# A change to a kernel

A Trainium2 kernel in raw Bass. Each change is traced through the code before it is run; then its result is given, and at the end why.

## The inputs

From the reference program:

~~~python
D_MODEL = 1024
BATCH = 1
SEQ = 256
DEPTH = 2
HG_HEADS = 4
HG_DK = 128
HG_DV = 128
HG_F = HG_HEADS * HG_DK
HG_V = HG_HEADS * HG_DV
HG_CHUNK = 64
SB_HEADS = 8
SB_DH = 64
SB_W = SB_HEADS * SB_DH
SB_BLOCK = 128
PEER_HEADS = 8
PEER_NKEYS = 128
PEER_N = PEER_NKEYS * PEER_NKEYS
PEER_DKEY = 128
PEER_TOPK = 16
PEER_TOK_BLOCK = 16
DN_ALPHA = (2.0 * DEPTH) ** 0.25
DN_BETA = (8.0 * DEPTH) ** -0.25
LN_EPS = 1e-5
RMS_EPS = 1e-6
IN_SIZES = (HG_F, HG_F, HG_V, HG_V, SB_W, SB_W, SB_W, D_MODEL, D_MODEL)
IN_WIDTH = sum(IN_SIZES)
IN_SPLITS = tuple(int(s) for s in np.cumsum(IN_SIZES)[:-1])
GRID_W = 64
CTX_LEN = 256
N_MIXERS = 2
N_HEADS = 16
N_KV_HEADS = 4
HEAD_DIM = D_MODEL // N_HEADS
GROUP = N_HEADS // N_KV_HEADS
Q_DIM = N_HEADS * HEAD_DIM
KV_DIM = N_KV_HEADS * HEAD_DIM
WINDOW = 128
BLOCK = 128
ROPE_THETA = 10000.0
ROPE_QUARTER = HEAD_DIM // 4
CONV_WIDTH = 3
D_FF = 2816
N_MOD = 9
NEG_INF = -1e30
HALF_STEP = 0.5
_drawn_inputs = setup_inputs
def setup_inputs(seed=0):
    out = dict(first_inputs(seed))
    for name, value in second_inputs(seed + 1).items():
        if name != "x":
            out[name + "_2"] = value
    return out
def setup_inputs(seed=0):
    import zlib
    import numpy as np
    out = dict(_drawn_inputs(seed))
    spreads = {}
    factors = {'b_ada': 4.563, 'lb_logits': 8.0, 'hg_norm_g': 32.316, 'attn_sink_2': 8.0}
    for name, (base, spread) in spreads.items():
        noise = np.random.default_rng([zlib.crc32(name.encode()), seed]).standard_normal(out[name].shape)
        drawn = base * np.exp(spread * noise) if base else spread * noise
        out[name] = jnp.asarray(drawn.astype(out[name].dtype))
    for name, factor in factors.items():
        out[name] = (out[name] * factor).astype(out[name].dtype)
    return out
~~~

## The kernel

This version passes the check below. Parts that the changes do not touch are left out, as marked.

~~~python
import math
from contextlib import ExitStack
import numpy as np
import concourse.bass as bass
from concourse import mybir
F32 = mybir.dt.float32
U32 = mybir.dt.uint32
F32R = mybir.dt.float32r
ALU = mybir.AluOpType
ACT = mybir.ActivationFunctionType
AX_X = mybir.AxisListType.X
P = 128
D = 1024
KC = D // P
SEQ = 256
TT = SEQ // P
# ... lines 17 to 20 left out
HG_HEADS = 4
SB_HEADS = 8
SB_DH = 64
PEER_HEADS = 8
TOPK = 16
# ... lines 26 to 35 left out
QUARTER = 1024
# ... lines 37 to 43 stand in the diff
V_C, V_C2, V_CCTX, V_BADA = 0, 8, 16, 24
V_BMOD = 0
# ... lines 46 to 49 left out
class Signal:
    def __init__(self, sem):
        self.sem = sem
        self.base = 0
    def at(self, k):
        return self.base + k
class Steps:
    def __init__(self, eng, count):
        self.eng, self.count, self.n = eng, count, count.base
    def tick(self, ins):
        ins.then_inc(self.count.sem, 1)
        self.n += 1
        self.count.base = self.n
    def wait(self):
        self.eng.wait_ge(self.count.sem, self.n)
    def link(self, ins):
        self.tick(ins)
        self.wait()
    def loop(self, turns, per_turn, body):
        start = self.n
        with self.eng.Fori(0, turns) as i:
            self.n = start + i * per_turn
            body(i)
        self.n = self.count.base = start + turns * per_turn
# ... lines 74 to 96 left out
    def __init__(self, name, n, chunks, cols, source, split, first, index, last, run, off):
        self.name, self.n, self.each, self.cols, self.last = name, n, chunks, cols, last
        self.source, self.split, self.first, self.index = source, split, first, index
        self.run, self.off = run, off
# ... lines 101 to 111 left out
    def __init__(self, order, landed_before):
        self.order, self.landed_before, self.tiles = order, landed_before, 0
class WeightStream:
    SLOTS = 4
    def __init__(self, raw, hi, lo, whole, landed, hi_made, lo_made, used, whole_used):
        self.raw, self.hi, self.lo, self.whole = raw, hi, lo, whole
        self.landed, self.hi_made, self.lo_made = landed, hi_made, lo_made
        self.used, self.whole_used = used, whole_used
        self.groups = []
        self.now = 0
        self.order = []
        self.held_by = []
        self.latest = [None] * self.SLOTS
        self.issued = 0
    def add(self, name, n, chunks, cols, source, split=True, last=None, deep=False):
        first = len(self.order)
# ... lines 128 to 152 left out
    def group(self, after=0):
        at = self.now + after
# ... lines 155 to 171 left out
        at = g.starts(t, 2 * half)
        cols = slice((c0 - at) * g.cols, (c1 - at) * g.cols)
# ... lines 174 to 178 left out
        slot, _ = g.place(t, j, turn)
# ... lines 180 to 228 left out
        before = self.groups[self.groups.index(g) - 1]
# ... lines 230 to 241 left out
        g, t, slot, _ = tile
# ... lines 243 to 268 left out
        first, step = cols.start // 512, cols.step // 512
# ... lines 270 to 280 left out
        unit, at = 2 * t + c0 // 4, c0 % 4
# ... lines 282 to 287 left out
def _build(nc, ctx, a, out):
    def sb(name, shape, dt=F32):
        return ctx.enter_context(nc.sbuf_tensor(name, shape, dt))
    def signal(name):
        return Signal(ctx.enter_context(nc.semaphore(name)))
# ... lines 293 to 299 left out
    y_tok = sb("y_tok", [P, TT, D])
# ... lines 301 to 303 left out
    columns_in = sb("columns", [P, COLUMNS])
    vcol = columns_in[:, 0:4 * P].rearrange("p (g n) -> p g n", g=4)
# ... lines 306 to 315 stand in the diff
    scol = sb("scol", [P, KC])
    bcol = sb("bcol", [P, KC])
# ... lines 318 to 321 left out
    rows = sb("rows", [P, 3, D])
    context_kT = sb("context_kT", [P, 4, SEQ])
    context_v = sb("context_v", [P, TT, NKV * HD])
    ps = ctx.enter_context(nc.psum_tensor("ps", [P, 4, 1024], F32))
    arena, parts, side, first_home = None, None, None, None
# ... lines 327 to 329 left out
    def begin_parts(name, size, dt=F32R, side_size=0):
        nonlocal parts, side, first_home
        inner.close()
        side, first_home = None, None
        if side_size:
            side = inner.enter_context(nc.sbuf_tensor(f"side_{name}", [P, side_size], F32))
# ... lines 336 to 338 left out
        if size:
            parts = inner.enter_context(nc.sbuf_tensor(f"parts_{name}", [P, size], dt))
    def begin_stretch(name, arena_size, parts_size, side_size=0):
        nonlocal arena
        inner.close()
        outer.close()
        arena = outer.enter_context(nc.sbuf_tensor(f"arena_{name}", [P, arena_size], F32))
        begin_parts(name, parts_size, F32R, side_size)
    def carve(*shapes, of=None):
        whole = arena if of is None else of
        at, out_ = 0, []
# ... lines 350 to 364 left out
    unit_free = [signal(f"unit_free_{u}") for u in range(2)]
    vec_step = signal("vec_step")
# ... lines 367 to 370 left out
    late_loaded = signal("late_loaded")
    stored = signal("stored")
    pe_done = signal("pe_done")
    vec_ready = signal("vec_ready")
    act_ready = signal("act_ready")
# ... lines 376 to 380 left out
    cols_ready = signal("cols_ready")
# ... lines 382 to 388 left out
    sb_scored = signal("stick_scores_made")
# ... lines 390 to 396 stand in the diff
    keys_copied = signal("keys_copied")
# ... lines 398 to 451 left out
    weights = WeightStream(raw, w_hi, w_lo, w_whole, halves_landed, hi_made, lo_made, used, whole_used)
# ... lines 453 to 489 left out
        at = MOD_BESIDE * l
# ... lines 491 to 509 left out
    with nc.Block(no_gpsimd_drain=True) as block:
# ... lines 511 to 517 left out
        def _(act):
            act.wait_ge(columns_loaded.sem, 16)
            act.wait_ge(vec_ready.sem, vec_ready.at(1))
# ... lines 521 to 523 left out
        @block.vector
# ... lines 525 to 530 stand in the diff
            v.link(dve.tensor_tensor(lbcol[:, 1, 0, :], vcol[:, 3, V_LB:V_LB + 4],
                                     vcol[:, 3, V_LB + 4:V_LB + 8], ALU.subtract))
            for u in range(2):
                dve.memset(stat[:, u:u + 1], 0.0).then_inc(unit_free[u].sem, 1)
# ... lines 535 to 583 left out
    def project_features(pe, t, bank, x_parts, j=None, turn=None, arrive=None, chunk_arrives=None):
# ... lines 585 to 637 left out
    def project_tokens(pe, t, place, x_parts, arrive=None, chunk_arrives=None):
# ... lines 639 to 679 left out
    def strip_products(pe, unit, start, part, chunks, columns=cond, opens=True):
        for c in range(chunks):
            k = start + c
            at = STRIP * (k % STRIPS)
            mm = pe.matmul(ps[at:at + STRIP, unit, 0:512], columns[:, k, :], part[:, c, :],
                           start=opens and k < STRIPS, stop=k >= KC - STRIPS,
                           skip_group_check=True)
        return mm
    def ada_modulation(l):
        n = ADA_FIRST
        dst, bias = adacol[:, l, :], vcol[:, 0, V_BADA + 48 * l:V_BADA + 48 * (l + 1)]
# ... lines 691 to 693 left out
        with nc.Block(no_gpsimd_drain=True) as block:
# ... lines 695 to 701 stand in the diff
            @block.tensor
# ... lines 703 to 751 left out
    def first_features(scale, shift, full):
        def register(block):
# ... lines 754 to 767 left out
            def _(dve):
# ... lines 769 to 771 left out
                for pair in range(KC // 2):
# ... lines 773 to 775 left out
                    dve.tensor_tensor(hT_lo[:, at, :], full[:, at, :], hT_hi[:, at, :].bitcast(F32),
                                      ALU.subtract).then_inc(pair_split.sem, 1)
# ... lines 778 to 789 left out
    def piece_of(chunk):
        return next(n for n, at in enumerate(PIECES) if chunk < at.stop)
# ... lines 792 to 798 stand in the diff
        with nc.Block(no_gpsimd_drain=True) as block:
            fetching(block, experts, heads)
            @block.tensor
            def _(pe):
                for t in range(TT):
# ... lines 804 to 807 left out
                    mm.then_inc(pe_done.sem, 1)
            @block.scalar
            def _(act):
                s_ = Steps(act, act_step)
# ... lines 812 to 827 left out
            def _(dve):
                dve.scalar_tensor_tensor(out=scol[:], in0=scale, scalar=1.0, in1=gain,
                                         op0=ALU.add, op1=ALU.mult).then_inc(cols_ready.sem, 1)
# ... lines 831 to 833 left out
                dve.reciprocal(stat[:, 4:6], stat[:, 2:4]).then_inc(vec_ready.sem, 1)
# ... lines 835 to 841 left out
    def broadcast_row(pe, column, unit):
        for c in range(KC):
# ... lines 844 to 854 stand in the diff
                sp.wait_ge(pair_split.sem, pair_split.base)
            beside.load_first(sp, w("w_ada", l))
# ... lines 857 to 870 left out
        def _(act):
            for t in range(n):
                split_ahead(act=act, tile=(t, t % 2, t // 2))
                if t == 1:
                    product_wait(act, t)
                    act.activation(sg.rearrange("p h t -> p (h t)"), ps[:, t % 2, :], ACT.Sigmoid)
                    act.activation(km.rearrange("p h t -> p (h t)"), ps[:, t % 2, :],
                                   ACT.Sigmoid, scale=-1.0).then_inc(unit_free[t % 2].sem, 1)
# ... lines 879 to 883 left out
                elif t == 5:
# ... lines 885 to 890 stand in the diff
                unit_wait(dve, 1, 1)
# ... lines 892 to 894 left out
                for h in range(HG_HEADS):
# ... lines 896 to 909 stand in the diff
                    scale_gates()
                if t == 4:
                    dve.wait_ge(forget_logged.sem, forget_logged.at(1))
# ... lines 913 to 926 stand in the diff
                    dve.tensor_copy(dst, ps[:, t % 2, :]).then_inc(unit_free[t % 2].sem, 1)
# ... lines 928 to 932 left out
# ... lines 933 to 947 stand in the diff
                    at = slice(64 * n, 64 * n + 64)
# ... lines 949 to 965 stand in the diff
            if g:
                pe.wait_ge(sb_kept.sem, sb_kept.at(g))
            for n in range(2):
                h = 2 * g + n
                dst = self.summed[64 * n:64 * n + 64, :]
                pe.matmul(dst, self.vb[:, 0, h * 64:(h + 1) * 64], self.S[:, n, 0:SEQ],
                          start=True, stop=False, skip_group_check=True)
# ... lines 973 to 998 stand in the diff
            v.link(dve.tensor_copy(hi, self.summed))
# ... lines 1000 to 1012 stand in the diff
            act.activation(g, ps[:, (t + 1) % 2, :], ACT.Sigmoid).then_inc(unit_free[(t + 1) % 2].sem, 1)
# ... lines 1014 to 1019 stand in the diff
                beside.feed(sp)
            @block.tensor
            def _(pe):
                issued = [0]
# ... lines 1024 to 1060 stand in the diff
                        b = h * TT + t
                        dst = ps[:, 1, t * 512 + h * P:t * 512 + (h + 1) * P]
                        mm = pe.matmul(dst, scores[:, b * P:(b + 1) * P], ia[:, t, h * P:(h + 1) * P],
                                       start=True, stop=(t == 0))
                        if t == 1:
# ... lines 1066 to 1072 stand in the diff
                    for h in range(HG_HEADS):
# ... lines 1074 to 1076 left out
                    mm.then_inc(pe_done.sem, 1)
                if pair == 3:
                    pe.wait_ge(sb_kept.sem, sb_kept.at(stick.GROUPS))
                    beside.turn_rows(pe)
# ... lines 1081 to 1097 stand in the diff
            @block.vector
            def _(dve):
# ... lines 1100 to 1153 stand in the diff
                dve.wait_ge(outputs_kept.sem, outputs_kept.at(1))
# ... lines 1155 to 1157 left out
                dve.tensor_scalar(stat[:, 0:8], stat[:, 0:8], 1.0 / P, RMS_EPS, ALU.mult, ALU.add) \
                   .then_inc(vec_ready.sem, 1)
                v.link(dve.tensor_tensor(o_flat, o_flat, ga.rearrange("p t n -> p (t n)"), ALU.mult))
                dve.wait_ge(act_ready.sem, act_ready.at(2 + NL))
                v.link(dve.reciprocal(stat[:, 16:24], stat[:, 8:16]))
                o_heads = o_flat.rearrange("p (b e) -> p b e", e=P)
# ... lines 1164 to 1170 stand in the diff
                        gain = vcol[:, 3, V_HGG + 4 * l + h:V_HGG + 4 * l + h + 1]
                        src = ps[:, 0, h * SEQ:(h + 1) * SEQ]
# ... lines 1173 to 1179 left out
                    if part == 0:
                        v.wait()
# ... lines 1182 to 1306 left out
        for signal_ in (merged, merged_rounded, merged_split):
# ... lines 1308 to 1423 left out
        for signal_ in (pair_turned, pair_modulated, pair_split):
# ... lines 1425 to 1430 left out
        first = at + (2 * l + k) * KC
# ... lines 1432 to 1502 left out
        def __init__(self, conditions, targets):
            self.conditions, self.targets = conditions, targets
            self.tiles = sum(n for n, _, _, _ in targets)
            self.wide = side[:, 0:2 * STRIP * KC].rearrange("p (c n) -> p c n", c=KC)
            self.row = side[:, 2 * STRIP * KC:2 * STRIP * KC + 512]
            self.turned = ps[:, 3, 512 + SEQ:512 + SEQ + 4 * STRIP].rearrange("p (b n) -> p b n", n=STRIP)
            assert self.tiles * conditions <= STRIP
        def spread(self, dve, v):
            v.link(dve.memset(self.wide, 0.0))
            v.tick(dve.tensor_copy(self.wide[:, :, self.HOME:self.HOME + self.conditions],
                                   cond[:, :, 0:self.conditions]))
# ... lines 1514 to 1516 left out
        def halves(self, pe, first, last):
            for n in range(first, min(last, 2 * self.tiles)):
                tile, half = n // 2, n % 2
                at = self.HOME - self.conditions * tile
                columns = self.wide[:, :, at:at + STRIP]
                if tile == 0:
                    if half == 0:
                        pe.wait_ge(first_beside.sem, first_beside.at(16))
                    start = half * KC // 2
                    strip_products(pe, 3, start, self.first_tile[:, start:start + KC // 2, :], KC // 2,
                                   columns, True)
                    continue
                t = tile - 1
                if half == 0:
                    self.sections = weights.sections(pe, t, t % 2, t // 2)
                start, chunks, (part,) = next(self.sections)
                mm = strip_products(pe, 3, start, part, chunks, columns, False)
                weights.section_done(mm)
# ... lines 1535 to 1616 left out
        tiles, mod_tensor, mod_scalar = modulation_programs(
            l, rows[:, 0, :].rearrange("k (u n) -> k u n", u=2))
# ... lines 1619 to 1737 left out
        def __init__(self, l, hf_tok, index, gate, grow, acts, small):
            self.hf_tok, self.index, self.gate, self.grow, self.acts = hf_tok, index, gate, grow, acts
            self.y = hf_tok
            self.tile = ps[:, EXPERT_UNIT, :]
            self.own_last = l > 0
            self.last_tile = ps[:, EXPERT_UNIT + 1, :] if self.own_last else self.tile
            self.tables = [a[name].rearrange("l n d -> (l n) d") for name in ("peer_u", "peer_v")]
            self.cell = small[:, 32:48]
            self.done, self.fetched = 0, 0
            self.helped = HEADS // 2 if l else HEADS - 6
            self.cells = small[:, 48:80].rearrange("p (s k) -> p s k", s=2)
            self.diagonals = parts[:, 0:2 * SHARED * P].rearrange("p (s r n) -> p s r n", s=2, r=SHARED)
# ... lines 1750 to 1796 left out
        def use(self, dve, head, first, last, turn=0):
# ... lines 1798 to 1889 left out
    def fetching(block, experts, heads, rows_ahead=0):
# ... lines 1891 to 1894 left out
    def renew(dve, v, t):
        v.link(dve.tensor_tensor(x_tok[:, t, :], y_tok[:, t, :], rows[:, 1, :], ALU.mult))
        v.link(dve.tensor_tensor(x_tok[:, t, :], x_tok[:, t, :], rows[:, 2, :], ALU.add))
    def close_layer(block, l, experts):
        last = l == DEPTH - 1
        first, heads = experts.done, HEADS - experts.done
# ... lines 1901 to 2401 left out
        sums = stat[:, 32:40].rearrange("p (t g) -> p t g", g=4)[:, :, 0:parts_y]
# ... lines 2403 to 2412 left out
        cols = slice(g * width, (g + 1) * width)
# ... lines 2414 to 2548 left out
    def token_out(block, name, h, ready=None):
# ... lines 2550 to 2627 left out
        at = V_NG + (l * 6 + k) * KC
# ... lines 2629 to 2637 left out
    def ffn(block, name, parts_y, l, k, gain, closing=None):
# ... lines 2639 to 2659 left out
        at = V_CW + k * KC + c
# ... lines 2661 to 2743 left out
        arrive, row_kept = entry(block)
# ... lines 2745 to 2833 left out
        for signal_ in (conv_tapped, conv_mixed, conv_rounded):
# ... lines 2835 to 2855 left out
    def rotate(dve, v, t, heads, out_, src, cos, sin, tmp, halves=(0, 1)):
# ... lines 2857 to 2942 left out
        arrive, row_kept = entry(block)
# ... lines 2944 to 2997 left out
        for signal_ in (heads_rotated, heads_turned, heads_copied):
# ... lines 2999 to 3002 left out
    def window_attention(block, qkT, rot, rotate_late, kzT, vx, vz, s, pT, band, sink, less_sink):
# ... lines 3004 to 3039 left out
            def values(k):
                i, t = divmod(k, 2)
                pe.wait_ge(copied.sem, copied.at(2 * k + 2))
                if k in (8, 12):
                    pe.wait_ge(cols_ready.sem, cols_ready.at(k // 4 - 1))
                if k == 4:
                    pe.wait_ge(heads_copied.sem, heads_copied.at(TT))
                kv = i // 2
                at = i % 4 * SEQ + t * P
                for c in range(4):
                    v = (vx if c < 2 else vz)[:, c % 2, kv * HD:(kv + 1) * HD]
                    for e in range(2):
                        mm = pe.matmul(ps[64 * e:64 * e + 64, 3, at:at + P], v, pT[:, k % 2, e, c, :],
                                       start=(c == 0), stop=(c == 3), skip_group_check=True)
                mm.then_inc(summed.sem, 1)
# ... lines 3055 to 3153 left out
        for signal_ in (scored, peaked, expd, sink_expd, summed):
            signal_.base += STAGES
        queries_scaled.base += 1
        for signal_ in (heads_rotated, heads_turned, heads_copied):
            signal_.base += TT
        cols_ready.base += KC // 2
        def ready(pe, pair):
            pe.wait_ge(cols_ready.sem, features + pair + 1)
        return ready
    ada_modulation(0)
    for l in range(DEPTH):
# ... lines 3165 to 3171 stand in the diff
            oa_hi, oa_lo, ob_hi, ob_lo = carve((4, SEQ), (4, SEQ), (4, SEQ), (4, SEQ), of=parts)
# ... lines 3173 to 3179 stand in the diff
            if l == 0:
                beside = SideModulation(1, [own, (ADA_FIRST, 0, adacol[:, 1, 0:at].unsqueeze(2),
                                                  vcol[:, 0, V_BADA + 48:V_BADA + 48 + at])])
            else:
# ... lines 3184 to 3200 stand in the diff
        pqT = rest[:, 0:2048].rearrange("p (h t) -> p h t", h=PEER_HEADS)
        keys = rest[:, 2048:3072].rearrange("p (h t) -> p h t", h=PEER_HEADS)
# ... lines 3203 to 3239 left out
    scores, qk, rot, vx, qkT, cos, sin, tmp, band, sink, less_sink, pT = carve(
# ... lines 3241 to 3248 left out
        finish(block, left)
# ... lines 3250 to 3257 stand in the diff
    ang = np.stack([(tok // grid_w).astype(np.float32)[:, None] * freq,
# ... lines 3259 to 3262 left out
    keys = tok.reshape(TT, P)[::-1]
# ... lines 3264 to 3272 stand in the diff
    }
# ... lines 3274 to 3292 left out
    rows = np.zeros((4, P, P), np.float32)
    def put(g, at, name, part=slice(None)):
# ... lines 3295 to 3313 left out
        np.tile(np.arange(TOPK, dtype=np.float32), (P, 1)),
# ... lines 3315 to 3333 left out
~~~

## The check

Each version is built for the chip and then run in the instruction-level simulator with its race detector on. The run must end, and the outputs must be finite and agree with the reference within bounds. A version can fail by a data race, a semaphore race, a deadlock, NaN or inf, wrong values, a read of memory that it has not written, or a refusal by the build. The simulator fills memory that was never written with NaN and refuses most reads of bytes that still belong to an earlier tile.

## Change 1, to the kernel above

~~~diff
--- before.py
+++ after.py
@@ -37,7 +37,8 @@
 ADA_FIRST = 4
 BESIDE_MIXERS = (12, 10)
 MOD_BESIDE = 2
-LEVELS = (64, 32, 16, 8, 4, 2, 1)
+LEVELS = (16, 8, 4, 2, 1, 64, 32)
+FINE = 5
 STRIP = 32
 CANDS = TOPK + (TOPK - 1) * 8
 STRIPS = P // STRIP
@@ -306,10 +307,14 @@
     ident = columns_in[:, 4 * P:5 * P]
     iota16 = columns_in[:, 5 * P:5 * P + TOPK]
     strip_sum = columns_in[:, 5 * P + TOPK:COLUMNS]
-    tri = sb("tri", [P, P])
+    less_tri = sb("less_tri", [P, P])
     before_neg = sb("before_neg", [P, P])
+    less_ones = sb("less_ones", [P, P])
+    mask_parts = sb("mask_parts", [P, 2, P], F32R)
     ones = sb("ones", [P, P])
-    level_mask = sb("level_mask", [P, len(LEVELS) + 1, P], U32)
+    level_mask = sb("level_mask", [P, P + (FINE + 1) * STRIP], U32)
+    coarse_mask = level_mask[:, 0:P]
+    fine_mask = level_mask[:, P:].rearrange("p (n q) -> p n q", q=STRIP)
     cond = sb("cond", [P, KC, STRIP])
     adacol = sb("adacol", [P, DEPTH, 48])
     modcol = sb("modcol", [P, DEPTH, 72, 2])
@@ -390,7 +395,6 @@
     sb_logged = signal("stick_logs_made")
     sb_lost = signal("stick_losses_made")
     sb_summed = signal("stick_losses_summed")
-    sb_left = signal("stick_rest_made")
     sb_weighed = signal("stick_weights_made")
     sb_valued = signal("stick_values_summed")
     sb_kept = signal("stick_values_kept")
@@ -525,6 +529,7 @@
         def _(dve):
             v = Steps(dve, vec_step)
             v.tick(dve.memset(ones[:], 1.0))
+            v.tick(dve.memset(less_ones[:], -1.0))
             dve.memset(cond[:], 0.0).then_inc(vec_ready.sem, 1)
             dve.wait_ge(columns_loaded.sem, 16)
             v.tick(dve.memset(lbcol[:, 0, 0, :], 0.0))
@@ -695,7 +700,8 @@
             @block.sync
             def _(sp):
                 weights.feed(sp)
-                for dst, src in ((tri, "k_tri"), (before_neg, "k_before_neg"), (level_mask, "k_levels")):
+                for dst, src in ((less_tri, "k_less_tri"), (before_neg, "k_before_neg"),
+                                 (level_mask, "k_levels")):
                     sp.dma_start(dst[:], a[src]).then_inc(late_loaded.sem, 16)
                 sp.dma_start(z_tok[:], a["ctx_2"][0].rearrange("(t p) d -> p t d", p=P)) \
                   .then_inc(late_loaded.sem, 16)
@@ -792,7 +798,7 @@
     def keep_busy(pe, n, to=None):
         to = ps[:, 0, 0:256] if to is None else to
         for _ in range(n):
-            pe.matmul(to, ident[:], level_mask[:, 0:2, :].rearrange("p g n -> p (g n)").bitcast(F32),
+            pe.matmul(to, ident[:], level_mask[:, 0:2 * P].bitcast(F32),
                       start=True, stop=True)
     def context_norm(scale, shift, gain, full, experts, heads):
         normed = y_tok
@@ -844,11 +850,12 @@
             mm = pe.matmul(ps[:, unit, c * P:(c + 1) * P], column(c).to_broadcast([P, P]), ident[:],
                            start=True, stop=True)
         return mm
-    def input_projection(block, l, qa, sg, km, ia, ga, qb, kb, vb, B, cleared, beside, arrive):
+    def input_projection(block, l, qa, sg, km, ia, ga, qb, kb, vb, B, E, cleared, beside, arrive):
         weights.begin(f"in{l}")
-        flat = {4: qa, 2: qb, 3: kb}
+        flat = {4: qa, 3: kb}
         tokens = {0: ia, 6: vb}
         n = 7
+        assert math.frexp(SB_DH)[0] == 0.5 and math.frexp(SB_DH)[1] % 2
         @block.sync
         def _(sp):
             if l:
@@ -885,6 +892,8 @@
                     product_wait(act, t)
                     act.activation(ga.rearrange("p t n -> p (t n)"), ps[:, t % 2, :],
                                    ACT.Sigmoid).then_inc(act_ready.sem, 1)
+            act.wait_ge(cols_ready.sem, cols_ready.at(1))
+            act.activation(E, E, ACT.Exp).then_inc(act_ready.sem, 1)
         @block.vector
         def _(dve):
             def scale_gates():
@@ -896,14 +905,16 @@
                     ins = dve.tensor_scalar(sg[:, h, :], sg[:, h, :], lbcol[:, l, 1, h:h + 1],
                                             lbcol[:, l, 0, h:h + 1], ALU.mult, ALU.add)
                 ins.then_inc(forget_scaled.sem, 1)
+            v = Steps(dve, vec_step)
             if l:
-                renew(dve, Steps(dve, vec_step), 1)
+                renew(dve, v, 1)
             for t in range(n):
                 split_ahead(dve=dve, tile=(t, t % 2, t // 2))
+                if t < 2:
+                    for ap in cleared[3 * t:3 * t + 3]:
+                        dve.memset(ap, 0.0)
                 if t == 0:
-                    for ap in cleared:
-                        dve.memset(ap, 0.0)
-                    beside.spread(dve, Steps(dve, vec_step))
+                    beside.spread(dve, v)
                 if t == 1:
                     continue
                 if t == 2:
@@ -913,14 +924,25 @@
                     for h in range(HG_HEADS):
                         for m in range(TT):
                             b = h * TT + m
-                            dve.tensor_tensor_scan(
+                            v.tick(dve.tensor_tensor_scan(
                                 B[:, b * P:(b + 1) * P], ones[:], sg[:, h, m * P:(m + 1) * P], 0.0,
-                                ALU.mult, ALU.add)
+                                ALU.mult, ALU.add))
+                if t == 5 and l == 0:
+                    dve.wait_ge(late_loaded.sem, 16 * 4)
+                    dve.tensor_copy(mask_parts[:, 0, :], ident)
+                    dve.tensor_copy(mask_parts[:, 1, :], before_neg[:])
+                if t == 5:
+                    v.wait()
+                    level_gaps(dve, v, B, E, 0)
                 product_wait(dve, t)
                 if t == 5:
                     dve.wait_ge(act_ready.sem, act_ready.at(1))
                     g = ga.rearrange("p t n -> p (t n)")
                     dve.tensor_tensor(g, ps[:, t % 2, :], g, ALU.mult) \
+                       .then_inc(unit_free[t % 2].sem, 1)
+                elif t == 2:
+                    dve.tensor_scalar(qb.rearrange("p h t -> p (h t)"), ps[:, t % 2, :],
+                                      1.0 / math.sqrt(SB_DH), None, ALU.mult) \
                        .then_inc(unit_free[t % 2].sem, 1)
                 else:
                     dst = flat.get(t, tokens.get(t)).rearrange("p h t -> p (h t)")
@@ -933,15 +955,15 @@
     class StickBreaking:
         GROUPS = SB_HEADS // 2
         WIDTH = SEQ + P
-        def __init__(self, qb, kb, vb, obT, Y, L, S):
+        def __init__(self, qb, kb, vb, obT, L, S):
             self.qb, self.kb, self.vb, self.obT = qb, kb, vb, obT
-            self.Y, self.L, self.S = Y, L, S
+            self.L, self.S = L, S
             self.bank = [ps[:, 2, n * 512:n * 512 + self.WIDTH] for n in range(2)]
             self.banks = ps[:, 2, :].rearrange("p (h n) -> p h n", h=2)[:, :, 0:self.WIDTH]
             self.summed = ps[:, 3, 512:512 + SEQ]
         def scores(self, pe, g):
             if g:
-                pe.wait_ge(sb_left.sem, sb_left.at(g))
+                pe.wait_ge(sb_weighed.sem, sb_weighed.at(g))
             for keys, queries, cols in ((slice(0, P), slice(0, SEQ), slice(0, SEQ)),
                                         (slice(P, SEQ), slice(P, SEQ), slice(SEQ, self.WIDTH))):
                 for n in range(2):
@@ -949,17 +971,19 @@
                     pe.matmul(self.bank[n][:, cols], self.kb[at, g, keys], self.qb[at, g, queries],
                               start=cols.start == 0, stop=False, skip_group_check=True)
             for n in range(2):
-                for cols in (slice(0, P), slice(SEQ, self.WIDTH)):
-                    mm = pe.matmul(self.bank[n][:, cols], ident[:], before_neg[:],
-                                   start=False, stop=True, skip_group_check=True)
+                edges = self.bank[n].rearrange("p (k s) -> p k s", s=P)[:, 0:3:2, :]
+                mm = pe.matmul(edges, mask_parts[:, 0, :], mask_parts[:, 1, :].unsqueeze(1).to_broadcast([P, 2, P]), start=False, stop=False, skip_group_check=True)
             mm.then_inc(sb_scored.sem, 1)
         def sums(self, pe, g):
             pe.wait_ge(sb_lost.sem, sb_lost.at(g + 1))
             for n in range(2):
                 u, L = self.bank[n], self.L
-                pe.matmul(u[:, 0:SEQ], tri[:], L[:, n, 0:SEQ], start=True, stop=False)
-                pe.matmul(u[:, P:SEQ], ones[:], L[:, n, SEQ:], start=False, stop=True)
-                mm = pe.matmul(u[:, SEQ:], tri[:], L[:, n, SEQ:], start=True, stop=True)
+                pe.matmul(u[:, 0:SEQ], less_tri[:], L[:, n, 0:SEQ],
+                          start=False, stop=False, skip_group_check=True)
+                pe.matmul(u[:, P:SEQ], less_ones[:], L[:, n, SEQ:],
+                          start=False, stop=True, skip_group_check=True)
+                mm = pe.matmul(u[:, SEQ:], less_tri[:], L[:, n, SEQ:],
+                               start=False, stop=True, skip_group_check=True)
             mm.then_inc(sb_summed.sem, 1)
         def values(self, pe, g):
             pe.wait_ge(sb_weighed.sem, sb_weighed.at(g + 1))
@@ -973,26 +997,19 @@
                 mm = pe.matmul(dst[:, P:SEQ], self.vb[:, 1, h * 64:(h + 1) * 64], self.S[:, n, SEQ:],
                                start=False, stop=True, skip_group_check=True)
             mm.then_inc(sb_valued.sem, 1)
-        def sizes(self, act, s_, g):
-            scale = 1.0 / math.sqrt(SB_DH)
+        def logs(self, act, s_, g):
             act.wait_ge(sb_scored.sem, sb_scored.at(g + 1))
-            act.activation(self.Y, self.banks, ACT.Copy, scale=scale)
-            s_.tick(act.activation(self.L, self.banks, ACT.Abs, scale=scale))
-        def logs(self, act, s_):
-            s_.wait()
+            s_.link(act.activation(self.L, self.banks, ACT.Abs))
             s_.link(act.activation(self.L, self.L, ACT.Exp, scale=-1.0))
             act.activation(self.L, self.L, ACT.Ln, bias=1.0).then_inc(sb_logged.sem, 1)
         def weights(self, act, g):
-            act.wait_ge(sb_left.sem, sb_left.at(g + 1))
-            act.activation(self.S, self.S, ACT.Exp).then_inc(sb_weighed.sem, 1)
-        def losses(self, dve, v, g):
+            act.wait_ge(sb_summed.sem, sb_summed.at(g + 1))
+            act.activation(self.S, self.banks, ACT.Exp).then_inc(sb_weighed.sem, 1)
+        def losses(self, dve, g):
             L = self.L
             dve.wait_ge(sb_logged.sem, sb_logged.at(g + 1))
-            dve.scalar_tensor_tensor(out=L, in0=self.Y, scalar=0.0, in1=L,
+            dve.scalar_tensor_tensor(out=L, in0=self.banks, scalar=0.0, in1=L,
                                      op0=ALU.max, op1=ALU.add).then_inc(sb_lost.sem, 1)
-        def rest(self, dve, v, g):
-            dve.wait_ge(sb_summed.sem, sb_summed.at(g + 1))
-            dve.tensor_tensor(self.S, self.Y, self.banks, ALU.subtract).then_inc(sb_left.sem, 1)
         def keep(self, dve, v, g):
             dve.wait_ge(sb_valued.sem, sb_valued.at(g + 1))
             hi, lo = [o[:, g, :] for o in self.obT]
@@ -1000,13 +1017,22 @@
             dve.tensor_tensor(lo, self.summed, hi.bitcast(F32), ALU.subtract) \
                .then_inc(sb_kept.sem, 1)
         def end(self):
-            for signal_ in (sb_scored, sb_logged, sb_lost, sb_summed, sb_left, sb_weighed, sb_valued,
-                            sb_kept):
+            for signal_ in (sb_scored, sb_logged, sb_lost, sb_summed, sb_weighed, sb_valued, sb_kept):
                 signal_.base += self.GROUPS
-    BESIDE_VALUES = ((2, 3, 3, 3), (2, 3, 3, 3))
-    BESIDE_LEVELS = ((2, 1, 2, 1, 2, 1, 2, 2), (2, 1, 1, 1, 1, 0, 1, 2))
+    BESIDE_VALUES = ((2, 3, 3, 3), (2, 2, 3, 3))
+    BESIDE_LEVELS = ((2, 1, 2, 1, 2, 1, 2, 2), (2, 1, 1, 1, 1, 1, 1, 2))
+    def halves(ap, m):
+        r = ap.rearrange("p (b two m) -> p b two m", two=2, m=m)
+        return r[:, :, 0, :], r[:, :, 1, :]
+    def level_gaps(dve, v, B, E, n):
+        m = LEVELS[n]
+        b_lo, b_hi = halves(B, m)
+        e_lo, e_hi = halves(E, m)
+        mid = b_lo[:, :, m - 1:m].to_broadcast([P, 1024 // (2 * m), m])
+        v.link(dve.tensor_tensor(e_hi, b_hi, mid, ALU.subtract))
+        dve.tensor_tensor(e_lo, mid, b_lo, ALU.subtract).then_inc(cols_ready.sem, 1)
     def mixers(l, qa, sg, km, ia, ga, oaT, tmp, beside, stick, gates):
-        B, E, qe, ke, scores, cross, o, sq = tmp
+        B, E, qe, ke, scores, fine, cross, o, sq = tmp
         blocks = HG_HEADS * TT
         def keep_gate(act, t):
             g = gates[:, t * 4:(t + 1) * 4, :].rearrange("p b t -> p (b t)")
@@ -1014,6 +1040,8 @@
         NL = len(LEVELS)
         assert sum(BESIDE_VALUES[l]) + sum(BESIDE_LEVELS[l]) == 2 * beside.tiles
         ahead = weights.first_tile(weights.named(f"gates{l}"))
+        def fine_place(n):
+            return (ps[:, 0, 0:SEQ], ps[:, 1, 0:SEQ], ps[:, 1, 512:512 + SEQ])[n % 3]
         with nc.Block(no_gpsimd_drain=True) as block:
             @block.sync
             def _(sp):
@@ -1024,37 +1052,47 @@
                 def fill(n):
                     beside.halves(pe, issued[0], issued[0] + n)
                     issued[0] += n
-                def stick_step(n):
-                    g = n // 2
-                    if n % 2:
-                        stick.sums(pe, g)
-                        return
+                def fine_blocks(place, keys, queries):
+                    for b in range(blocks):
+                        for first in range(0, P, STRIP):
+                            cols = slice(b * P + first, b * P + first + STRIP)
+                            mm = pe.matmul(place[first:first + STRIP, b * STRIP:(b + 1) * STRIP],
+                                           keys[:, cols], queries[:, cols],
+                                           start=True, stop=True, skip_group_check=True)
+                    mm.then_inc(pe_done.sem, 1)
+                def coarse_blocks(m, keys, queries):
+                    for b in range(blocks):
+                        for first in range(0, P, 2 * m):
+                            lower = slice(b * P + first, b * P + first + m)
+                            upper = slice(b * P + first + m, b * P + first + 2 * m)
+                            mm = pe.matmul(ps[first:first + m, 0, upper], keys[:, lower],
+                                           queries[:, upper], start=True, stop=True,
+                                           skip_group_check=True)
+                    mm.then_inc(pe_done.sem, 1)
+                def level(n):
+                    pe.wait_ge(vec_ready.sem, vec_ready.at(1 + n))
+                    if n < FINE:
+                        fine_blocks(fine_place(n + 1), ke[n % 2], qe[n % 2])
+                    elif n < NL:
+                        coarse_blocks(LEVELS[n], ke[n % 2], qe[n % 2])
+                    else:
+                        for h in range(HG_HEADS):
+                            mm = pe.matmul(ps[:, 1, 512 + h * P:512 + (h + 1) * P],
+                                           ke[n % 2][:, 2 * h * P:(2 * h + 1) * P],
+                                           qe[n % 2][:, (2 * h + 1) * P:(2 * h + 2) * P],
+                                           start=True, stop=True)
+                        mm.then_inc(pe_done.sem, 1)
+                fine_blocks(fine_place(0), km.rearrange("p h t -> p (h t)"), qa.rearrange("p h t -> p (h t)"))
+                for g in range(stick.GROUPS):
                     stick.scores(pe, g)
                     if g:
                         stick.values(pe, g - 1)
                     fill(BESIDE_VALUES[l][g])
-                for h in range(HG_HEADS):
-                    for t in range(TT):
-                        b = h * TT + t
-                        mm = pe.matmul(ps[:, 0, b * P:(b + 1) * P], km[:, h, t * P:(t + 1) * P],
-                                       qa[:, h, t * P:(t + 1) * P], start=True, stop=True)
-                mm.then_inc(pe_done.sem, 1)
-                for n in range(NL):
-                    stick_step(n)
-                    pe.wait_ge(vec_ready.sem, vec_ready.at(1 + n))
-                    for b in range(blocks):
-                        mm = pe.matmul(ps[:, (n + 1) % 2, b * P:(b + 1) * P],
-                                       ke[:, b * P:(b + 1) * P], qe[:, b * P:(b + 1) * P],
-                                       start=True, stop=True)
-                    mm.then_inc(pe_done.sem, 1)
-                    fill(BESIDE_LEVELS[l][n])
-                stick_step(NL)
-                pe.wait_ge(vec_ready.sem, vec_ready.at(1 + NL))
-                for h in range(HG_HEADS):
-                    mm = pe.matmul(ps[:, 0, h * P:(h + 1) * P], ke[:, 2 * h * P:(2 * h + 1) * P],
-                                   qe[:, (2 * h + 1) * P:(2 * h + 2) * P], start=True, stop=True)
-                mm.then_inc(pe_done.sem, 1)
-                fill(BESIDE_LEVELS[l][NL])
+                    level(2 * g)
+                    fill(BESIDE_LEVELS[l][2 * g])
+                    level(2 * g + 1)
+                    stick.sums(pe, g)
+                    fill(BESIDE_LEVELS[l][2 * g + 1])
                 pe.wait_ge(vec_ready.sem, vec_ready.at(2 + NL))
                 for t in range(TT):
                     for h in range(HG_HEADS):
@@ -1066,7 +1104,7 @@
                             mm = pe.matmul(dst, cross[:, h * P:(h + 1) * P],
                                            ia[:, 0, h * P:(h + 1) * P], start=False, stop=True)
                 mm.then_inc(pe_done.sem, 1)
-                stick.values(pe, NL // 2)
+                stick.values(pe, stick.GROUPS - 1)
             def between(pe, pair):
                 if pair == 2:
                     pe.wait_ge(vec_ready.sem, vec_ready.at(4 + NL))
@@ -1081,17 +1119,22 @@
             @block.scalar
             def _(act):
                 s_ = Steps(act, act_step)
-                for n in range(NL + 1):
-                    if n and n % 2 == 0:
-                        stick.sizes(act, s_, n // 2)
+                def exponentials(n):
                     act.wait_ge(cols_ready.sem, cols_ready.at(1 + n))
-                    act.activation(E[:], E[:], ACT.Exp).then_inc(act_ready.sem, 1)
-                    if n == 0:
-                        stick.sizes(act, s_, 0)
-                    if n % 2 == 0:
-                        stick.logs(act, s_)
-                    else:
-                        stick.weights(act, n // 2)
+                    if n < NL:
+                        act.activation(E[n % 2], E[n % 2], ACT.Exp).then_inc(act_ready.sem, 1)
+                        return
+                    tb, te = [ap.rearrange("p (h t m) -> p h t m", t=TT, m=P) for ap in (B, E[n % 2])]
+                    act.activation(te[:, :, 1, :], tb[:, :, 1, :], ACT.Exp)
+                    act.activation(te[:, :, 0, :], te[:, :, 0, :], ACT.Exp).then_inc(act_ready.sem, 1)
+                exponentials(1)
+                for g in range(stick.GROUPS):
+                    stick.logs(act, s_, g)
+                    if 2 * g + 2 <= NL:
+                        exponentials(2 * g + 2)
+                    stick.weights(act, g)
+                    if 2 * g + 3 <= NL:
+                        exponentials(2 * g + 3)
                 act.wait_ge(vec_ready.sem, vec_ready.at(3 + NL))
                 act.activation(stat[:, 8:16], stat[:, 0:8], ACT.Sqrt).then_inc(act_ready.sem, 1)
                 beside.keep_rows(act)
@@ -1100,54 +1143,57 @@
                 v = Steps(dve, vec_step)
                 q_all = qa.rearrange("p h t -> p (h t)")
                 k_all = km.rearrange("p h t -> p (h t)")
-                def take(n):
+                scores_b = scores.rearrange("p (b t) -> p b t", t=P)
+                fine_b = fine.rearrange("p (b q) -> p b q", q=STRIP)
+                def take_fine(n):
                     dve.wait_ge(pe_done.sem, pe_done.at(n + 1))
-                    mask = level_mask[:, n, :].unsqueeze(1).to_broadcast([P, blocks, P])
                     v.link(dve.copy_predicated(
-                        scores.rearrange("p (b t) -> p b t", t=P), mask,
-                        ps[:, n % 2, :].rearrange("p (b t) -> p b t", t=P)))
-                for n, m in enumerate(LEVELS):
-                    nb = 1024 // (2 * m)
-                    def halves(ap):
-                        r = ap.rearrange("p (b two m) -> p b two m", two=2, m=m)
-                        return r[:, :, 0, :], r[:, :, 1, :]
-                    b_lo, b_hi = halves(B)
-                    e_lo, e_hi = halves(E)
-                    mid = b_lo[:, :, m - 1:m].to_broadcast([P, nb, m])
-                    v.tick(dve.tensor_tensor(e_hi, b_hi, mid, ALU.subtract))
-                    v.wait()
-                    dve.tensor_tensor(e_lo, mid, b_lo, ALU.subtract).then_inc(cols_ready.sem, 1)
+                        fine_b, fine_mask[:, n, :].unsqueeze(1).to_broadcast([P, blocks, STRIP]),
+                        fine_place(n).rearrange("p (b q) -> p b q", q=STRIP)))
+                def gaps(n):
+                    if n < NL:
+                        level_gaps(dve, v, B, E[n % 2], n)
+                    elif n == NL:
+                        tb, te = [ap.rearrange("p (h t m) -> p h t m", t=TT, m=P) for ap in (B, E[n % 2])]
+                        dve.tensor_tensor(te[:, :, 0, :],
+                                          tb[:, :, 0, P - 1:P].to_broadcast([P, HG_HEADS, P]),
+                                          tb[:, :, 0, :], ALU.subtract).then_inc(cols_ready.sem, 1)
+                def scaled(n):
+                    dve.wait_ge(act_ready.sem, act_ready.at(1 + n))
+                    if n >= 2:
+                        dve.wait_ge(pe_done.sem, pe_done.at(n))
+                    if n < NL:
+                        tiles = [halves(ap, LEVELS[n]) for ap in (E[n % 2], qe[n % 2], ke[n % 2], q_all, k_all)]
+                    else:
+                        tiles = [ap.rearrange("p (h t m) -> p h t m", t=TT, m=P)
+                                 for ap in (E[n % 2], qe[n % 2], ke[n % 2], q_all, k_all)]
+                        tiles = [(ap[:, :, 0, :], ap[:, :, 1, :]) for ap in tiles]
+                    (e_lo, e_hi), (_, q_hi), (k_lo, _), (_, qa_hi), (ka_lo, _) = tiles
+                    v.link(dve.tensor_tensor(q_hi, qa_hi, e_hi, ALU.mult))
+                    dve.tensor_tensor(k_lo, ka_lo, e_lo, ALU.mult).then_inc(vec_ready.sem, 1)
+                gaps(1)
+                for n in range(NL + 1):
+                    scaled(n)
                     if n % 2:
-                        stick.losses(dve, v, n // 2)
-                    if n >= 1:
-                        take(n - 1)
+                        stick.losses(dve, n // 2)
+                    if n + 2 <= NL:
+                        dve.wait_ge(vec_ready.sem, vec_ready.at(1 + n))
+                        gaps(n + 2)
+                    if 1 <= n <= FINE + 1:
+                        take_fine(n - 1)
                     if n and n % 2 == 0:
                         stick.keep(dve, v, n // 2 - 1)
-                    dve.wait_ge(act_ready.sem, act_ready.at(1 + n))
-                    if n >= 1:
-                        dve.wait_ge(pe_done.sem, pe_done.at(n + 1))
-                    v.link(dve.tensor_tensor(halves(qe)[1], halves(q_all)[1], e_hi, ALU.mult))
-                    dve.tensor_tensor(halves(ke)[0], halves(k_all)[0], e_lo, ALU.mult) \
-                       .then_inc(vec_ready.sem, 1)
-                    dve.wait_ge(vec_ready.sem, vec_ready.at(1 + n))
-                    if n % 2:
-                        stick.rest(dve, v, n // 2)
-                tiles = [ap.rearrange("p (h t m) -> p h t m", t=TT, m=P) for ap in (B, E, qe, ke, q_all, k_all)]
-                tb, te, tq, tk, tqa, tka = tiles
-                v.link(dve.tensor_copy(te[:, :, 1, :], tb[:, :, 1, :]))
-                dve.tensor_tensor(te[:, :, 0, :], tb[:, :, 0, P - 1:P].to_broadcast([P, HG_HEADS, P]),
-                                  tb[:, :, 0, :], ALU.subtract).then_inc(cols_ready.sem, 1)
-                stick.losses(dve, v, NL // 2)
-                take(NL - 1)
-                dve.wait_ge(act_ready.sem, act_ready.at(1 + NL))
+                    if n == FINE + 1:
+                        for j in range(STRIPS):
+                            strip = slice(j * STRIP, (j + 1) * STRIP)
+                            v.tick(dve.tensor_copy(scores_b[strip, :, strip], fine_b[strip]))
+                        v.wait()
                 dve.wait_ge(pe_done.sem, pe_done.at(NL + 1))
-                v.link(dve.tensor_tensor(tq[:, :, 1, :], tqa[:, :, 1, :], te[:, :, 1, :], ALU.mult))
-                dve.tensor_tensor(tk[:, :, 0, :], tka[:, :, 0, :], te[:, :, 0, :], ALU.mult) \
-                   .then_inc(vec_ready.sem, 1)
-                take(NL)
-                stick.rest(dve, v, NL // 2)
+                v.link(dve.copy_predicated(
+                    scores_b, coarse_mask.unsqueeze(1).to_broadcast([P, blocks, P]),
+                    ps[:, 0, :].rearrange("p (b t) -> p b t", t=P)))
                 dve.wait_ge(pe_done.sem, pe_done.at(NL + 2))
-                dve.tensor_copy(cross[:], ps[:, 0, 0:512]).then_inc(vec_ready.sem, 1)
+                dve.tensor_copy(cross[:], ps[:, 1, 512:1024]).then_inc(vec_ready.sem, 1)
                 dve.wait_ge(pe_done.sem, pe_done.at(NL + 3))
                 o_flat = o.rearrange("p t n -> p (t n)")
                 dve.tensor_copy(o_flat, ps[:, 1, :]).then_inc(outputs_kept.sem, 1)
@@ -1164,7 +1210,7 @@
                 dve.tensor_tensor(o_heads, o_heads,
                                   stat[:, 16:24].unsqueeze(2).to_broadcast([P, 8, P]), ALU.mult) \
                    .then_inc(vec_ready.sem, 1)
-                stick.keep(dve, v, NL // 2)
+                stick.keep(dve, v, stick.GROUPS - 1)
                 dve.wait_ge(pe_done.sem, pe_done.at(4 + NL))
                 for part in range(2):
                     for h in range(HG_HEADS):
@@ -3165,7 +3211,7 @@
         with nc.Block(no_gpsimd_drain=True) as block:
             if l:
                 arrive = close_layer(block, l - 1, experts)
-            begin_stretch(f"layer{l}", 11264, 4096, 1024)
+            begin_stretch(f"layer{l}", 11264, 4096, 1024 + 2 * D)
             (qa, sg, km, ia, ga, qb, kb, vb, work) = carve(
                 (4, SEQ), (4, SEQ), (4, SEQ), (TT, 512), (TT, 512), (4, SEQ), (4, SEQ), (TT, 512),
                 (3072,))
@@ -3173,7 +3219,9 @@
             if not l:
                 arrive = first_features(adacol[:, l, 8:16], lambda c: adacol[:, l, c:c + 1],
                                         arena[:, 0:2048].rearrange("p (c t) -> p c t", t=SEQ))(block)
-            ke, scores, cross = work[:, 0:1024], work[:, 1024:2048], work[:, 2048:2560]
+            scores, cross, fine = work[:, 1024:2048], work[:, 2048:2560], work[:, 2560:2816]
+            E = (rows[:, 1, :], sg.rearrange("p h t -> p (h t)"))
+            qe, ke = (rows[:, 2, :], side[:, 1024:1024 + D]), (work[:, 0:1024], side[:, 1024 + D:1024 + 2 * D])
             at = 4 * ADA_FIRST
             own = (12 - ADA_FIRST, 0, adacol[:, l, at:48].unsqueeze(2),
                    vcol[:, 0, V_BADA + 48 * l + at:V_BADA + 48 * (l + 1)])
@@ -3184,17 +3232,16 @@
                 beside = SideModulation(3, [own, (MOD_BESIDE, 1, modcol[:, 1, 0:4 * MOD_BESIDE],
                                                   vcol[:, 2, V_BMOD:V_BMOD + 4 * MOD_BESIDE])])
             assert beside.tiles == BESIDE_MIXERS[l]
-            input_projection(block, l, qa, sg, km, ia, ga, qb, kb, vb, rows[:, 0, :], (rows[:, 2, :], ke, scores),
-                             beside, arrive)
+            input_projection(block, l, qa, sg, km, ia, ga, qb, kb, vb, rows[:, 0, :], E[0],
+                             (qe[0], ke[0], scores, qe[1], ke[1], fine), beside, arrive)
         oaT, obT = (oa_hi, oa_lo), (ob_hi, ob_lo)
         _, gates = carve((4096,), (2 * KC, SEQ))
         o = y_tok[:, 0, :].rearrange("p (t n) -> p t n", t=TT)
         weights.turn_to(f"beside{l}")
-        Y, L, S = [ap[:, 0:2 * StickBreaking.WIDTH].rearrange("p (n w) -> p n w", n=2)
-                   for ap in (sg.rearrange("p h t -> p (h t)"), y_tok[:, 0, :], y_tok[:, 1, :])]
+        L, S = [y_tok[:, k, 0:2 * StickBreaking.WIDTH].rearrange("p (n w) -> p n w", n=2) for k in range(2)]
         mixers(l, qa, sg, km, ia, ga, oaT,
-               (rows[:, 0, :], rows[:, 1, :], rows[:, 2, :], ke, scores, cross, o, rows[:, 1, :]),
-               beside, StickBreaking(qb, kb, vb, obT, Y, L, S), gates)
+               (rows[:, 0, :], E, qe, ke, scores, fine, cross, o, rows[:, 1, :]),
+               beside, StickBreaking(qb, kb, vb, obT, L, S), gates)
         hf_tok, index, gate, small, rest = carve((TT, D), (TT, PEER_HEADS, TOPK),
                                                  (TT, PEER_HEADS, TOPK), (128,), (8576,))
         index = index.bitcast(U32)
@@ -3250,8 +3297,10 @@
 def constants():
     i = np.arange(P)
     s, t = i[:, None], i[None, :]
-    levels = [s == t] + [(s // (2 * m) == t // (2 * m)) & (s % (2 * m) < m) & (t % (2 * m) >= m)
-                         for m in LEVELS]
+    level = lambda m, t: (s // (2 * m) == t // (2 * m)) & (s % (2 * m) < m) & (t % (2 * m) >= m)
+    q = np.arange(STRIP)[None, :] + s // STRIP * STRIP
+    levels = [np.logical_or.reduce([level(m, t) for m in LEVELS[FINE:]]), s == q] \
+        + [level(m, q) for m in LEVELS[:FINE]]
     tok = np.arange(SEQ)
     grid_w, quarter = 64, HD // 4
     freq = (np.float32(10000.0) ** (-np.arange(quarter, dtype=np.float32) / np.float32(quarter)))
@@ -3264,9 +3313,9 @@
     band = np.where(np.abs(keys[None, :, :] - q[:, :, None]) <= 128, 0.0, NEG).astype(np.float32)
     f = np.float32
     return {
-        "k_tri": (s >= t).astype(f),
+        "k_less_tri": -(s >= t).astype(f),
         "k_before_neg": np.where(s < t, 0.0, NEG).astype(f),
-        "k_levels": np.ascontiguousarray(np.stack(levels, 1).astype(np.uint32)),
+        "k_levels": np.ascontiguousarray(np.concatenate(levels, 1).astype(np.uint32)),
         "k_cos": table(np.cos),
         "k_sin": table(np.sin),
         "k_band": band,
~~~

### Trace

1. The diff in order.
- LEVELS is reordered to (16,8,4,2,1,64,32) and FINE=5 added.
- `tri` becomes `less_tri`; `less_ones` and `mask_parts` (F32R) are new; `level_mask` becomes [P,320], split into coarse and fine views.
- `sb_left` is removed.
- `less_ones` gets a memset, and the DMA list loads `k_less_tri`. `keep_busy` reads `level_mask[:, 0:2 * P]`.
- `input_projection`: gains E, six cleared buffers over t=0,1, ticked scans, mask copies, level 0's gaps and Exp, and a scaled qb.
- StickBreaking: Y goes; scores, mask and negated sums accumulate in banks 4 and 5.
- `mixers`: fine levels go to 256-column places, coarse levels to unit 0, cross to unit 1; E, qe, ke become pairs.
- Carving: side grows to 3072 words; E[1] is sg; qe[1] and ke[1] lie in side.
- Constants: new masks and negated triangle.

2. Are masks and shapes consistent? `concatenate(levels, 1)` gives 128+32+5·32 = 320 columns, equal to `P + (FINE + 1) * STRIP`. Fine column 0 is `s == q`, columns 1..5 are m=16..1, and `take_fine(n)` uses `fine_mask[:, n, :]` against the product of level n-1, with n=0 the plain km·qa product. The coarse mask joins 64 and 32. The `q` in `band` must come from the omitted lines, since no earlier printed line defined it in the old version. `keep_busy` reads 256 of 320 columns. Shapes agree.

3. Are the mask parts written before use? DVE waits `late_loaded` at 64, which is four DMAs times 16: three constants and z_tok. Only the full count is awaited, as the Trainium skill's DMA page requires of a shared semaphore. Any further increments would be in omitted lines. The copies then convert to F32R, so both matmul operands have that type. They happen at l=0 in the projection's block; PE reads in the later mixers block, and the tensors persist for l=1.

4. Clearing: t=0 clears qe[0], ke[0], scores; t=1 clears qe[1], ke[1], fine, before `continue`. `spread` writes side 0:512, and the row uses 512:1024, so 1024:3072 is disjoint. `fine` is work 2560:2816, after cross 2048:2560 and inside 3072. At l=1, `renew` links its reads of rows 1 and 2 before the memset and before E[0] is written at t=5.

5. Level 0 in the projection: eight scans tick, `v.wait()` covers them, then `level_gaps` links e_hi and increments `cols_ready` on e_lo. ACT waits `cols_ready.at(1)` after its loop and increments `act_ready` a second time. DVE's wait at t=5 is on the first increment, from the ga Sigmoid. Could these wait on each other? ACT issues that Sigmoid before waiting for `cols_ready`, and DVE issues the gaps before waiting for the Sigmoid, so neither blocks. In mixers `scaled(0)` waits `act_ready.at(1)`, which this Exp meets if the base advances past the Sigmoid; that line is omitted, but the older mixers needed the same advance.

6. Mixers counts. `gaps(1)` makes `cols_ready` 2; n=0 makes gaps(2), 3; n=5 makes gaps(7), 8. `exponentials(n)` waits 1+n, hence 2..8. `act_ready` reaches 8, and Sqrt makes 9 = 2+NL. `pe_done`: initial 1, level(n) makes n+2, level(7) makes 9, values make 10 = NL+3. `vec_ready`: 8 from scaled, cross 9. The totals match the retained waits.

7. Is there a cycle? PE at g=0: scores 0, level 0 (vec_ready 1), level 1 (2), sums 0 (lost 1). DVE n=1 runs scaled(1), then losses(0), which needs ACT logs(0), needing only scores 0. DVE n=2 needs `act_ready` 3 from exponentials(2), placed after logs(0) and fed by gaps(2) at n=0. keep(0) needs values(0), needing weights(0), needing sums(0): all issued. Middle, n=4: exponentials(4) follows logs(1), whose scores(1) need weighed 1. Last, n=7: exponentials(7) follows weights(2); losses(3) needs logs(3), which needs scores(3). PE then passes level 7 and sums 3. values(3) needs `sb_kept` 3, given at n=6. No cycle.

8. Are the paired buffers reused too early? scaled(2) overwrites qe[0] and ke[0] after `pe_done.at(2)`, which is level(0); scaled(7) waits 7, level(5). gaps(n+2) rewrites E[n%2] after `vec_ready.at(1 + n)`, the completion of k_lo, with q_hi linked. For n=7 ACT writes `te[:, :, 1, :]` itself, but waits cols_ready 8, which follows scaled(5). Its two Exp instructions share the final increment; ScalarE is strict FIFO according to the Trainium skill on TensorE, and the old `sizes` likewise issued Copy without an increment before later signalled work that released Y's reader.

9. PSUM places. Products 0..5 go to bank 0, 2, 3, 0, 2, 3. Level(2) rewrites bank 0 after vec_ready 3; take_fine(0) finished at n=1. Level(3) rewrites bank 2 after take_fine(1) at n=2; level(4) rewrites bank 3 after take_fine(2) at n=3. Level(5) writes banks 0 and 1 after take_fine(3) at n=4. Level(7) writes bank 3 after take_fine(5) at n=6. While DVE reads one place, PE writes another bank: take_fine(4) reads bank 2 during level(4) in bank 3. The coarse read waits `pe_done` 8, with only bank 3 still to write among the level products. The fine and coarse outputs are 32- or 64-partition column tiles at 0, 32, 64 or 96, with nothing accumulating in them.

10. Does coverage produce the old scores? Fine strips are copied into the diagonal squares of cleared scores after take_fine(5), waited, and then coarse cells overlay them. m=64 writes partitions 0:64 by queries 64:128; m=32 writes 0:32 and 64:96 by their upper queries. Those are exactly the coarse mask's cells. Unselected PSUM is not copied. Strips not yet written in qe or ke hold cleared finite values.

11. Stick accumulation. The first score matmul has `start=True`; columns 256:384 then meet clear bits and overwrite. The mask adds at blocks 0 and 2, the diagonals. Sums use `start=False`, so the bits set make them add -triangle·L: bank = Y - sums, and Exp is then the old result. qb's 1/8 factor replaces the scale. Reading before `stop` looked suspicious; the Trainium skill on PSUM permits synchronised mid-group reads on hardware, and every matmul on these banks carries `skip_group_check=True`.

12. Order around those banks: Abs is linked before losses reads them; sums waits `sb_lost`; weights waits `sb_summed`; the next scores waits `sb_weighed`, replacing `sb_left`. L is rewritten after scores g, behind sums g-1 on PE. S is rewritten after sums g, behind values g-1. `losses` has one PSUM input.

13. Remaining items. Fills: l=0 gives 11+13=24, l=1 gives 10+10=20, equal to 2·12 and 2·10. L lies under o, but o is written after `pe_done` 10, behind sums 3. Space: side +8192, new masks +1536, level_mask -2816, so +6912 bytes; the total cannot be formed from printed lines.

14. Weighing: no printed line shows a fault. The riskiest new access is accumulation on banks that ACT and DVE read in between; `pe.wait_ge(sb_lost.sem, sb_lost.at(g + 1))` closes it, with the `sb_weighed` wait for reuse. What remains is unseen space and semaphore bases. The forecast is a pass.

Verdict before the run: it passes the check (chance of passing: 80 in 100).

### Result

The version passed the check. It also gave the right result on a Trainium2 chip.

## Why change 1 passed

A near version failed with a data race:

~~~text
PsumBankConflict: PSUM bank conflict (core 0): DVE READ(ps) and the earlier PE WRITE(ps) both use PSUM bank 2, partitions 0-31, and nothing orders them: the earlier instruction is PE instruction #707 and engine DVE is only synchronized with PE instructions through #630.
Prior Instruction I-1298 :  PE Matmult out=[dt.float32@ps_set+1248:[[4096, 32], [1, 32]]] in=[dt.float32@side_layer0_set+1920:[[3072, 128], [1, 32]], dt.float32@side_layer0_set+2944:[[3072, 128], [1, 32]]] start_tensor_calc=True stop_tensor_calc=True tile_size=(128, 32) tile_position=(0, 0) 
[cut]
~~~

From that version to this one:

~~~diff
--- before.py
+++ after.py
@@ -1042,5 +1042,5 @@
         ahead = weights.first_tile(weights.named(f"gates{l}"))
         def fine_place(n):
-            return ps[:, 1, n % 2 * 512:n % 2 * 512 + SEQ]
+            return (ps[:, 0, 0:SEQ], ps[:, 1, 0:SEQ], ps[:, 1, 512:512 + SEQ])[n % 3]
         with nc.Block(no_gpsimd_drain=True) as block:
             @block.sync
~~~

The likeliest place to break is the fine products' PSUM home. DVE runs `scaled(n)`, which releases `level(n)`, and only afterwards `take_fine(n-1)`. So PE may write product n+1 while DVE still reads product n-1, and the two need different banks.

`[n % 3]` over bank 0, bank 2 and bank 3 gives that: n-1 and n+1 differ by 2. The place of n-1 is next written by product n+2 in `level(n+1)`, behind `vec_ready.at(2 + n)`. `scaled(n+1)` raises that count only after the linked `copy_predicated` of `take_fine(n-1)`.

The near version's `n % 2 * 512` put products n-1 and n+1 in one bank. Its PE write at `ps_set+1248` is bank 2, block 7, with operands at 1920 and 2944 in side: `qe[1]` and `ke[1]`. The fitting pair is likely `level(1)` writing product 2 against `take_fine(0)`; the message omits the DVE instruction's id. If #630 is the last mask matmul of `scores(0)`, fills of 8 and 8, `level(0)`'s 32 and the 29th matmul of `level(1)` make 77, which is #707.

The Trainium skill's PSUM page and the message agree: two engines on one bank and quadrant need an order, whatever the columns.

The trace in hindsight. The forecast was right. Step 9 decided it: it listed banks 0, 2, 3 for the six products and put each reuse after the matching `take_fine`. Recounted, all of that holds, as do the counts in step 6 (`cols_ready` 8, `pe_done` 10), the fills 24 and 20, and +6912 bytes. 

Step 14 named the stick-breaking banks as the riskiest access, whereas the near version broke at the fine places, which step 9 had closed.

Steps 2 (the `q` in `band`), 3 (other `late_loaded` increments), 5 (the advance of the `act_ready` base) and 13 (the space total) leaned on left-out lines; the passing run settles these for this build.

To carry over. When a product is issued one step ahead and read one step behind, compare the banks of products n-1 and n+1: if the reader runs after the signal that releases the writer and nothing else orders the two, two alternating banks collide; here a third bank cures it.
